# A change to a kernel

A Trainium2 kernel in Tile. Each change is traced through the code before it is run; then its result is given, and at the end why.

## The inputs

From the reference program:

~~~python
D_MODEL = 1024
BATCH = 1
SEQ = 512
DEPTH = 1
HEAD_DIM = 64
A_HEADS = 6
A_BRANCHES = ((128, 1), (512, 4), (2048, 16))
B_HEADS = 4
B_KEY_DIM = 32
B_VAL_DIM = 64
B_GATE_RANK = 16
B_GATE_TAU = 16.0
B_CHUNK = 16
C_HEADS = 6
C_BLOCK = 256
C_TOPK = 3
C_QCHUNK = 16
REL_BUCKETS = 32
REL_MAX_DIST = 2048
D_FF = 4 * D_MODEL
EPS = 1e-6
NEG_INF = -1e30
A_WIDTH = A_HEADS * HEAD_DIM
B_QK = B_HEADS * B_KEY_DIM
B_WIDTH = B_HEADS * B_VAL_DIM
C_WIDTH = C_HEADS * HEAD_DIM
MIX_WIDTH = A_WIDTH + B_WIDTH + C_WIDTH
IN_SIZES = (A_WIDTH, A_WIDTH, A_WIDTH, B_QK, B_QK, B_WIDTH, B_WIDTH, B_GATE_RANK, C_WIDTH, C_WIDTH, C_WIDTH)
IN_WIDTH = sum(IN_SIZES)
kernel_name = "hybrid_dilated_gla_moba_block"
_drawn_inputs = setup_inputs
def setup_inputs(seed: int = 0) -> dict:
    key = jax.random.key(seed)
    ks = jax.random.split(key, 14)
    f32 = jnp.float32
    nrm = lambda k, shape, s: (jax.random.normal(k, shape, f32) * s)
    return {
        "x": nrm(ks[0], (BATCH, SEQ, D_MODEL), 1.0),
        "norm1_w": 1.0 + nrm(ks[1], (DEPTH, D_MODEL), 0.02),
        "w_in": nrm(ks[2], (DEPTH, D_MODEL, IN_WIDTH), D_MODEL ** -0.5),
        "gla_w_a2": nrm(ks[3], (DEPTH, B_GATE_RANK, B_QK), B_GATE_RANK ** -0.5),
        "gla_b_a": nrm(ks[4], (DEPTH, B_QK), 0.1),
        "gla_norm_w": 1.0 + nrm(ks[5], (DEPTH, B_WIDTH), 0.02),
        "w_out": nrm(ks[6], (DEPTH, MIX_WIDTH, D_MODEL), MIX_WIDTH ** -0.5),
        "norm2_w": 1.0 + nrm(ks[7], (DEPTH, D_MODEL), 0.02),
        "w_ff1": nrm(ks[8], (DEPTH, D_MODEL, D_FF), D_MODEL ** -0.5),
        "w_ff2": nrm(ks[9], (DEPTH, D_FF, D_MODEL), D_FF ** -0.5),
        "rel_bias": nrm(ks[10], (REL_BUCKETS, A_HEADS + C_HEADS), 0.2),
        "final_norm_w": 1.0 + nrm(ks[11], (D_MODEL,), 0.02),
    }
def setup_inputs(seed=0):
    import zlib
    import numpy as np
    out = dict(_drawn_inputs(seed))
    spreads = {}
    factors = {'norm1_w': 3.58,
     'gla_b_a': 4.015,
     'gla_norm_w': 8.0,
     'norm2_w': 10.307,
     'final_norm_w': 8.026,
     'rel_bias': 3.944}
    for name, (base, spread) in spreads.items():
        noise = np.random.default_rng([zlib.crc32(name.encode()), seed]).standard_normal(out[name].shape)
        drawn = base * np.exp(spread * noise) if base else spread * noise
        out[name] = __import__('jax').numpy.asarray(drawn.astype(out[name].dtype))
    for name, factor in factors.items():
        out[name] = (out[name] * factor).astype(out[name].dtype)
    return out
~~~

## The kernel

This version passes the check below. Parts that the changes do not touch are left out, as marked.

~~~python
import math
from contextlib import ExitStack
import numpy as np
import concourse.bass as bass
import concourse.tile as tile
from concourse import mybir
from concourse._compat import with_exitstack
F32 = mybir.dt.float32
F32R = mybir.dt.float32r
I32 = mybir.dt.int32
AF = mybir.ActivationFunctionType
OP = mybir.AluOpType
AX = mybir.AxisListType
S = 512
D = 1024
KT = D // 128
NT = S // 128
NB = S // 128
EPS = 1e-6
BIG = 1e30
LEVELS = (64, 32, 16, 8, 4, 2, 1)
KBS = ((2,), (1, 3), (0,))
KO = (3, 4, 0, 1, 2, 5, 6, 7)
TAU = 1.0 / 16.0
LC, LT, LW, LN, WARM = 1.0, 0.5, 1.0, 0.0, 9
SWITCH = 0.2
BIGS, SLOTS, WPAIRS = 25, 52, 5
NC = 4
O_ORDER = (0, 1, 3, 5, 2, 4, 6)
PRODUCTS = ((0, "X", True, ((0, 0),)), (1, "Y", True, ((0, 0),)), (3, "Z", True, ((1, 1),)), (5, "Z", False, ((0, 1),)),
            (2, "X", False, ((0, 1),)), (4, "X", False, ((1, 1),)), (6, "X", False, ((1, 0),)))
class Op:
    def __init__(self, eng, method, args, kw):
        self.eng, self.method, self.args, self.kw = eng, method, args, kw
        self.out = args[0]
        outs = [args[0]]
        inner = [a for a in list(args[1:]) + [v for k, v in kw.items() if k != "accum_out"] if isinstance(a, bass.AP)]
        if kw.get("accum_out") is not None:
            outs.append(kw["accum_out"])
        if method == "tensor_tensor_reduce":
            outs.append(inner.pop())
        self.outs = [o.tensor.name for o in outs]
        self.ins = [a.tensor.name for a in inner] + (self.outs if "accum_op" in kw else [])
        n = 1
        for c in args[0].shape[1:]:
# ... lines 46 to 60 left out
        elif eng == "scalar":
            few = sum(a.shape[-1] == 1 and n > 4 for a in inner) + ("accum_out" in kw)
            self.cost = 0.09 + n / 1200 + 0.093 * few
        elif eng == "vector":
# ... lines 65 to 76 left out
    def __init__(self, name):
        self.name = name
    def __getattr__(self, method):
        return lambda *args, **kw: Op(self.name, method, args, kw)
class Any:
    def __init__(self, *ops, late=None):
        self.ops = ops
        self.late = late or {}
PE, ACT, DVE, POOL, SP = (Engine(n) for n in ("tensor", "scalar", "vector", "gpsimd", "sync"))
class Plan:
    LAT = 0.12
    def __init__(self, nc, resources):
        self.nc = nc
        self.clock = dict(tensor=0.0, scalar=0.0, vector=0.0, gpsimd=0.0, sync=0.0, dge=0.0, dma=0.0)
        self.ready = {}
        self.done = {}
        self.free = {k: [0.0] * n for k, n in resources.items()}
        self.streams = []
        self.now = 0.0
        self.mode = None
    def spawn(self, gen, prio=0):
        self.streams.append(dict(gen=gen, prio=prio, item=None, at=self.now, sent=None, n=len(self.streams)))
    def fire(self, key, t=None):
        self.done[key] = self.now if t is None else t
    def give(self, res):
        self.free[res].append(self.now)
    def start(self, op, at):
        return max([self.clock[op.eng], at] + [self.ready.get(n, 0.0) for n in op.ins])
    def issue(self, op, at):
        getattr(getattr(self.nc, op.eng), op.method)(*op.args, **op.kw)
        t = self.start(op, at)
        end = t + op.cost
        if op.mode:
            end += SWITCH * (self.mode not in (None, op.mode))
            self.mode = op.mode
        self.clock[op.eng] = end
        if op.method == "dma_start":
            if "accum_op" in op.kw:
                self.clock["dma"] = max(self.clock["dma"], end + 1.0) + op.size / op.rate
                end = self.clock["dma"] + 3.0
            else:
                self.clock["dge"] = max(self.clock["dge"], t) + 0.47
                self.clock["dma"] = max(self.clock["dma"], self.clock["dge"] + 0.65) + op.size / op.rate
                end = self.clock["dma"] + 2.0
        for n in op.outs:
            self.ready[n] = max(self.ready.get(n, 0.0), end + self.LAT)
        return end
    def best(self, st):
        def end(o):
            return self.start(o, st["at"]) + o.cost + st["item"].late.get(o.eng, 0.0)
        return min(st["item"].ops, key=end) if isinstance(st["item"], Any) else st["item"]
    def run(self):
        while self.streams:
            cand, moved = None, False
            for st in list(self.streams):
                while True:
# ... lines 133 to 141 left out
                    if isinstance(it, tuple):
# ... lines 143 to 147 left out
                        elif kind == "wait":
                            if key not in self.done:
                                break
                            st["at"] = max(st["at"], self.done[key])
                        else:
                            if not self.free[key]:
                                break
                            t = min(self.free[key])
# ... lines 156 to 165 left out
            if cand is None:
                if moved:
                    continue
                if self.streams:
                    raise RuntimeError("streams wait for ever")
                return
            t, _, _, st, o = cand
            end = 0.0
            for x in o if isinstance(o, list) else [o]:
                end = max(end, self.issue(x, t))
            st["item"], st["sent"] = None, end
@with_exitstack
def hybrid_block_kernel(ctx: ExitStack, tc: tile.TileContext, xT_d, x_d, w0_d, wv_d, wqk_d, wo_d, w1_d, w2_d,
                        nw_d, ba_d, wa2_d, gw_d, fw_d, rb_d, oh_d, cst_d, lm_d, out_d):
    nc = tc.nc
    consts = ctx.enter_context(tc.tile_pool(name="consts", bufs=1))
    wp = ctx.enter_context(tc.tile_pool(name="wp", bufs=BIGS))
    sp = ctx.enter_context(tc.tile_pool(name="sp", bufs=1))
    dr = ctx.enter_context(tc.tile_pool(name="dr", bufs=1, space=bass.MemoryType.DRAM))
    ps = ctx.enter_context(tc.tile_pool(name="ps", bufs=2, space=bass.MemoryType.PSUM))
    ctx.enter_context(tc.manual_schedule())
    BANKS = dict(mm=2, s=2, pt=2, o=1, g=1)
    plan = Plan(nc, dict(BANKS, raw=3, rawv=5, rawo=8, w=WPAIRS, big=BIGS, raw2=3, part=5, lev=4, xp=2))
    spawn, fire, give = plan.spawn, plan.fire, plan.give
    late = dict(copy=LC, tt=LT)
    def slot(name, dt=F32, shape=(128, 512)):
        return sp.tile(list(shape), dt, name=name, tag="slot", bufs=SLOTS)
    def big(name, dt=F32, shape=(128, 1024)):
        return wp.tile(list(shape), dt, name=name, tag="big", bufs=BIGS)
    def small(name, shape):
        return sp.tile(list(shape), F32, name=name, tag="small_" + "_".join(map(str, shape)), bufs=16 if shape[1] <= 2 else 3)
    def bank(tag, name):
        return ps.tile([128, 512], F32, name=name, tag=tag, bufs=BANKS[tag])
    def f32(ap):
        return ap.bitcast(F32)
    def copy(out, src):
        return Any(ACT.activation(out, src, AF.Copy), DVE.tensor_copy(out, src), late=dict(vector=late["copy"]))
    def tt(out, a, b, op, dve=None):
        return Any(DVE.tensor_tensor(out, a, b, op=op), POOL.tensor_tensor(out, a, b, op=op),
                   late=dict(vector=late["tt"] if dve is None else dve))
    nw = consts.tile([128, 2, KT], F32)
    nw2 = consts.tile([128, KT], F32)
    nnw = consts.tile([128, KT], F32)
    hsel = consts.tile([128, 4], F32)
    bav = consts.tile([128, 1], F32)
    ones = consts.tile([128, 128], F32)
    eps = consts.tile([128, 1], F32)
    rstd = consts.tile([128, NT], F32)
    nrstd = consts.tile([128, NT], F32)
    cst, smask, misc = slot("cst"), slot("smask"), slot("misc")
    ident, flip, bmask = cst[:, 0:128], cst[:, 128:256], cst[:, 256:512]
    rb, wa2, gw = misc[:, 0:128], misc[:, 128:256], misc[:, 256:512]
    lmask = slot("lmask", I32, (128, len(LEVELS), 64))
    oneh = [slot("oneh", shape=(128, 320)) for _ in range(2)]
    alT = slot("alT", shape=(128, 512))
    xT = [slot("xT") for _ in range(KT)]
    tab = dr.tile([12, 640], F32, name="tab")
    R, Rn8, ssx = slot("R"), slot("Rn8"), slot("ssx")
    xh = [slot("xh", F32R) for _ in range(KT)]
    xl = [slot("xl", F32R) for _ in range(KT)]
    w0 = []
    pieces = []
    loaded = {}
    VB = {}
    raws = {}
    def piece(key, src, n=1024):
        pieces.append((key, src, n))
    def fetch():
        for key, src, n in pieces:
            if key[0] == "x":
                yield SP.dma_start(xT[key[1]], src)
                fire(("x", key[1]))
                continue
            if key[0] == "x3":
                x3[key[1:]] = slot("x3")
                yield SP.dma_start(x3[key[1:]], src)
                continue
            if key == "o":
                yield from fetch_o()
                continue
            if key == "v":
                yield from fetch_v()
                continue
            yield ("take", "raw")
            yield ("take", "big")
            raw = raws[key] = big("wraw")
            yield SP.dma_start(raw[:, :n], src)
            fire(("raw", key))
    def parts(key, src, n=1024):
        yield ("take", "w")
        yield ("take", "big")
        yield ("take", "big")
        hi = big("wh", F32R)
        lo = big("wl", F32R)
        loaded[key] = (hi, lo)
        if key[0] == units[0]:
            for c in (slice(0, 512), slice(512, 1024)):
                yield ACT.activation(hi[:, c], src[:, c], AF.Copy)
            for c in (slice(0, 512), slice(512, 1024)):
                yield DVE.tensor_tensor(lo[:, c], src[:, c], f32(hi[:, c]), op=OP.subtract)
            fire(("w", key))
            return
        if key == ("0", 0):
            for c in (slice(0, 272), slice(272, n)):
                yield DVE.tensor_copy(hi[:, c], src[:, c])
        else:
            yield ACT.activation(hi[:, :n], src[:, :n], AF.Copy)
        fire(("wh", key))
        yield DVE.tensor_tensor(lo[:, :n], src[:, :n], f32(hi[:, :n]), op=OP.subtract)
        fire(("w", key))
    def give_w():
        give("w")
        give("big")
        give("big")
    def cut():
        for key, src, n in pieces:
            if key[0] in ("x", "x3"):
                continue
            if key == "v":
                yield from cut_v()
                yield ("prio", 3)
                continue
            if key == "o":
                yield from cut_o()
                continue
            yield ("wait", ("raw", key))
            yield from parts(key, raws.pop(key), n)
            give("raw")
            give("big")
    def v_plus(n, ip, t, q):
        yield POOL.dma_start(t, wv_d[q[1], 2 * q[0] + ip], accum_op=OP.add)
        VB[n, ip] = t
        fire(("vB", n, ip))
    def fetch_v():
        for n, q, more in ((0, (0, 0), None), (1, (1, 0), None), (3, (0, 0), (0, 1)), (5, (1, 1), None), (4, (0, 1), (1, 1))):
            for ip in range(2):
                yield ("take", "rawv")
                yield ("take", "big")
                VB[n, ip] = t = big("wraw")
                yield SP.dma_start(t, wv_d[q[1], 2 * q[0] + ip])
                if more:
                    spawn(v_plus(n, ip, t, more), 3)
                else:
                    fire(("vB", n, ip))
    def cut_v():
        for n, *_ in PRODUCTS:
            if n == 2:
                yield ("prio", 0.8)
            for ip in range(2):
                yield ("wait", ("vB", n, ip))
                t = VB[n, ip]
                yield from parts(("v", n, ip), t)
                if n in (3, 2):
                    spawn(v_plus(*((2, ip, t, (1, 1)) if n == 3 else (6, ip, t, (1, 0)))), 3)
# ... lines 320 to 322 left out
    def x_sums():
        def block(t, m):
            return t[:, m * 256:(m + 1) * 256]
        def parts_of(n, src, scaled=True):
            yield ("take", "xp")
# ... lines 328 to 339 left out
            fire(("xs", n))
        yield ("wait", ("xl", 7))
        yield ("take", "big")
        s = big("xs")
# ... lines 344 to 362 left out
    def o_plus(n, ip, t, qs):
        for q in qs:
            yield POOL.dma_start(t, wo_d[q[0], q[1], ip], accum_op=OP.add)
        VB["o", n, ip] = t
        fire(("oB", n, ip))
    def fetch_x3():
        for t in range(NT):
            if t % 2 == 0:
                yield ("wait", ("qk", 4 + t // 2))
            for half in range(2):
                x3[t, half] = slot("x3")
                yield SP.dma_start(x3[t, half], x_d[t * 128:(t + 1) * 128, half * 512:half * 512 + 512])
                fire(("x3", t, half))
    def fetch_o():
        for n, q, more in ((0, (0, 0), None), (1, (1, 0), None), (5, (1, 1), None), (4, (0, 1), ((1, 1),))):
            for ip in range(2):
                yield ("take", "rawo")
                yield ("take", "big")
                VB["o", n, ip] = t = big("wraw")
                yield SP.dma_start(t, wo_d[q[0], q[1], ip])
                if more:
                    spawn(o_plus(n, ip, t, more), 3)
                else:
                    fire(("oB", n, ip))
    def cut_o():
        for n in O_ORDER:
            if n == 6:
                yield ("prio", 0.4)
            for ip in range(2):
                yield ("wait", ("oB", n, ip))
                t = VB["o", n, ip]
                yield from parts(("o", n, ip), t)
                if n in (0, 3, 2):
                    m, q = {0: (3, (0, 1)), 3: (2, (1, 1)), 2: (6, (1, 0))}[n]
                    spawn(o_plus(m, ip, t, (q,)), 3)
                else:
                    give("rawo")
                    give("big")
            fire(("o cut", n))
    XS = {}
    units = [(i, c) for c in range(NC) for i in (1, 2)]
    quads = {}
    B = {}
    def quad_d(u, q, ip):
        return (w1_d if u[0] == 1 else w2_d)[u[1], q[0], q[1], ip]
# ... lines 408 to 422 left out
    def give_raw():
        give("big")
        give("raw2")
    def sums_ff(u, ip):
        def plus(t, q):
            yield POOL.dma_start(t, quad_d(u, q, ip), accum_op=OP.add)
        def add(a, b):
            yield DVE.tensor_tensor(a, a, b, op=OP.add)
        def made(n, t):
            B[u, n, ip] = t
            fire(("B", u, n, ip))
        def done(n):
            yield ("wait", ("cut", u, n, ip))
        def loaded_(n):
            yield ("wait", ("quad", u, n, ip))
            return quads[u, n, ip]
# ... lines 439 to 454 left out
        else:
# ... lines 456 to 477 left out
            else:
                yield from done(5)
                yield from plus(b22, (0, 1))
                made(4, b22)
        yield from done(2)
        yield from plus(t, (1, 0))
        made(6, t)
# ... lines 485 to 487 left out
    def give_after(u, n, ip):
        def stream():
            yield ("wait", ("cut", u, n, ip))
            give_raw()
        spawn(stream(), 0)
    def fewer():
        for _ in range(2):
            yield ("take", "w")
    def cut_ff():
        for u in units:
            for o, (n, *_) in enumerate(PRODUCTS):
# ... lines 499 to 506 left out
                    yield ("prio", 1.5 + o)
                for ip in range(2):
                    yield ("wait", ("B", u, n, ip))
                    yield from parts((u, n, ip), B[u, n, ip])
                    fire(("cut", u, n, ip))
                    if n in (1, 4, 6):
                        give_raw()
    def scaled_x(k):
        yield ("wait", ("x", k))
        for c in (slice(0, 256), slice(256, 512)) if k == 0 else (slice(0, 512),):
            yield ACT.activation(xh[k][:, c], xT[k][:, c], AF.Copy, scale=nw[:, 0, k:k + 1])
        fire(("xh", k))
        if k == 0:
            yield ("wait", ("wh", ("0", 0)))
        yield DVE.scalar_tensor_tensor(xl[k], xT[k], nw[:, 0, k:k + 1], f32(xh[k]), op0=OP.mult, op1=OP.subtract)
        fire(("xl", k))
        sq = ssx if k == 0 else slot("sq")
        if k:
            yield ("wait", ("ssx", k - 1))
        yield ACT.activation(sq, xT[k], AF.Square)
        if k:
            yield DVE.tensor_tensor(ssx, ssx, sq, op=OP.add)
        fire(("ssx", k))
    def newton(y, m, t):
        yield DVE.tensor_tensor(t, y, y, op=OP.mult)
        yield DVE.scalar_tensor_tensor(t, t, -0.5, m, op0=OP.mult, op1=OP.mult)
        yield DVE.scalar_tensor_tensor(y, t, 1.5, y, op0=OP.add, op1=OP.mult)
    def rsqrt(y, m, t):
        yield ACT.activation(y, m, AF.Ln)
        yield ACT.activation(y, y, AF.Exp, scale=-0.5)
        yield from newton(y, m, t)
    def load_small():
        yield ("wait", ("xh", 1))
        for t, d in ((cst, cst_d[:, 0:512]), (smask, cst_d[:, 512:1024]), (hsel, cst_d[:, 1024:1028]), (rb[:34, :12], rb_d),
                     (bav, ba_d), (wa2[:16], wa2_d)):
            yield POOL.dma_start(t, d)
        for i in range(2):
            yield POOL.dma_start(oneh[i][:34], oh_d[:, i * 320:(i + 1) * 320])
        fire("consts")
        spawn(bias_table(oneh), 1)
        yield POOL.dma_start(lmask, lm_d)
        yield POOL.dma_start(gw, bass.AP(tensor=gw_d.tensor, offset=gw_d.offset, ap=[[0, 128], [1, 256]]))
    def row_scale():
        yield ("wait", "first6")
# ... lines 551 to 554 left out
        yield [PE.matmul(rsp[:, 2 * t:2 * t + 2], ssx[:, t * 128:(t + 1) * 128], ones[:, :2], start=True, stop=True)
               for t in range(NT)]
        ss = small("ss", (128, NT))
        yield DVE.tensor_scalar(ss[:, :, None], rsp[:, :2 * NT].rearrange("p (t c) -> p t c", c=2)[:, :, :1], 1.0 / D, EPS,
                                op0=OP.mult, op1=OP.add)
        give("mm")
        yield ("wait", "consts")
        tmp = small("tmp4", (128, NT))
        yield from rsqrt(rstd, ss, tmp)
        yield DVE.tensor_scalar(nrstd, rstd, -1.0, None, op0=OP.mult)
# ... lines 565 to 570 left out
        yield PE.matmul(rps, ones, diag, start=True, stop=True)
# ... lines 572 to 577 left out
    def bias_table(oneh):
        yield ("wait", "R")
        for i in range(2):
            yield ("take", "s")
            vt = bank("s", "vt")
            yield PE.matmul(vt[:, :320], rb, oneh[i], start=True, stop=True)
            vals = slot("vals", shape=(12, 320))
            yield DVE.tensor_copy(vals, vt[:12, :320])
            give("s")
            yield POOL.dma_start(tab[:, i * 320:(i + 1) * 320], vals)
        fire("tab")
    vB = [slot(f"vB{i}", shape=(128, 2, 256)) for i in range(2)]
    vS = {}
    st = {}
    G = {}
    gated = [0, 0]
    mf, mh, ml = [None] * 4, [None] * 4, [None] * 4
    MS = {}
    def mix_out(k, src, res):
        i = KO.index(k)
        m = i % 4
        lo_, hi_ = src[:, :256], src[:, 256:]
        def parts_of(n, s):
            hi, lo = (x[m] for x in MS[n])
            yield ACT.activation(hi, s, AF.Copy)
            yield DVE.tensor_tensor(lo, s, f32(hi), op=OP.subtract)
            fire(("m", n, m))
        def blocks(n):
            if n in (2, 3):
                MS[n] = []
                for _ in range(2):
                    yield ("take", "big")
                    t = big("ms", F32R)
                    MS[n].append([t[:, j * 256:(j + 1) * 256] for j in range(4)])
            elif n not in MS:
                MS[n] = [[t[:, j] for t in [slot("ms", F32R, (128, 2, 256)) for _ in range(2)] for j in range(2)] for _ in range(2)]
        if i < 4:
            mf[m] = slot("mf")
            yield ACT.activation(mf[m], src, AF.Copy)
            give(res)
            fire(("mf", m))
            yield from blocks(0)
            yield from parts_of(0, mf[m][:, :256])
            yield ("prio", 2)
            yield ("wait", "late mix")
            yield from blocks(4)
            s = slot("md")[:, :256]
            yield DVE.tensor_tensor(s, mf[m][:, :256], mf[m][:, 256:], op=OP.subtract)
            yield from parts_of(4, s)
            return
        mh[m] = slot("mh", F32R)
        ml[m] = slot("ml", F32R)
        yield ACT.activation(mh[m], src, AF.Copy)
        fire(("m", 1, m))
        yield DVE.tensor_tensor(ml[m], src, f32(mh[m]), op=OP.subtract)
        fire(("m", 6, m))
        yield ("wait", ("mf", m))
        if m == 0:
            for n in (3, 2):
                yield from blocks(n)
            fire("late mix")
        else:
            yield ("wait", "late mix")
        yield from blocks(5)
        if m < 3:
            yield ("prio", 2)
        t = slot("md", shape=(128, 2, 256))
        s, f = t[:, 0], t[:, 1]
        yield DVE.tensor_tensor(s, mf[m][:, 256:], hi_, op=OP.subtract)
        yield from parts_of(3, s)
        yield DVE.tensor_tensor(s, s, mf[m][:, :256], op=OP.subtract)
        yield DVE.tensor_tensor(f, s, lo_, op=OP.add)
        give(res)
        yield from parts_of(5, f)
        yield from parts_of(2, s)
# ... lines 653 to 657 left out
    def first():
        for k in range(KT):
            yield ("wait", ("xh", k))
            yield ("wait", ("wh", ("0", k)))
            wh, wl = loaded.pop(("0", k))
            for i, (xx, ww) in enumerate(((xh[k], wh), (xl[k], wh), (xh[k], wl))):
                if i:
                    yield ("wait", (("xl", k), ("w", ("0", k)))[i - 1])
                kw = dict(start=(k == 0 and i == 0), stop=(k == KT - 1 and i == 2))
                yield ([PE.matmul(acc_v[t][:, :272], xx[:, t * 128:(t + 1) * 128], ww[:, :272], **kw) for t in range(NT)]
# ... lines 668 to 672 left out
    def gla():
# ... lines 674 to 689 left out
        yield PE.matmul(zps, wa2, alT, start=True, stop=True)
        ab = slot("ab")
        la = slot("la")
        yield ACT.activation(ab, zps, AF.Abs, bias=bav)
        yield DVE.tensor_scalar(la, zps, bav, 0.0, op0=OP.add, op1=OP.min)
# ... lines 695 to 697 left out
        yield DVE.tensor_tensor(kB, acc_k, R, op=OP.mult)
# ... lines 699 to 702 left out
        yield ACT.activation(ab, ab, AF.Exp, scale=-1.0)
        yield ACT.activation(ab, ab, AF.Ln, bias=1.0)
        yield DVE.tensor_tensor(la, la, ab, op=OP.subtract)
        b = slot("b")
        yield DVE.tensor_tensor_scan(b, smask, la, 0.0, op0=OP.mult, op1=OP.add)
# ... lines 708 to 712 left out
        for h in range(4):
            yield POOL.memset(attn[h], 0.0)
        for l0 in range(0, len(LEVELS), 2):
            pair = list(enumerate(LEVELS))[l0:l0 + 2]
# ... lines 717 to 723 left out
            for i, (li, L) in enumerate(pair):
                kq = lev.pop(li)
                for n in range(NB):
                    for h in range(4):
# ... lines 728 to 730 left out
                                             c.rearrange("p (m l) -> p m l", l=2 * L)[:, :, L:], start=True, stop=True))
            yield ops
            for i, (li, L) in enumerate(pair):
                give("lev")
                m = 64 // L
                mk = lmask[:, li, :].rearrange("p (m l) -> p m l", l=L)[:, None, :, :].to_broadcast([128, NB, m, L])
                for h, r in enumerate(("s", "s", "pt", "pt")):
                    o4 = attn[h].rearrange("p n (m l) -> p n m l", l=2 * L)[:, :, :, L:]
                    src = lp[h][:, i * 256:i * 256 + 256].rearrange("p (n m l) -> p n m l", n=NB, l=L)
                    if L >= 32:
                        for j in range(m):
                            rows = slice(2 * L * j, 2 * L * j + L)
                            yield ACT.activation(o4[rows, :, j], src[rows, :, j], AF.Copy)
                    else:
                        yield DVE.copy_predicated(o4, mk, src)
                    if li == pair[-1][0]:
                        give(r)
        fire("attn")
        yield ("wait", "carry")
# ... lines 750 to 769 left out
        for i in range(2):
# ... lines 771 to 773 left out
            yield ACT.activation(sq, of, AF.Square)
            m8, y8, t8 = (small(x, (128, 8)) for x in ("m8", "y8", "t8"))
            yield DVE.tensor_reduce(m8, sq.rearrange("p (g v) -> p g v", v=64), axis=AX.X, op=OP.add)
            yield DVE.tensor_scalar(m8, m8, 1.0 / 64.0, EPS, op0=OP.mult, op1=OP.add)
            yield from rsqrt(y8, m8, t8)
# ... lines 779 to 788 left out
        for li, L in enumerate(LEVELS):
# ... lines 790 to 807 left out
        yield ACT.activation(ek, ek, AF.Exp, scale=TAU)
        yield DVE.tensor_tensor(ek, kB, ek, op=OP.mult)
# ... lines 810 to 812 left out
        yield ACT.activation(eq, b, AF.Exp, scale=TAU)
        yield DVE.tensor_tensor(eq, qB, eq, op=OP.mult)
        qk = slot("qk")
        yield DVE.tensor_tensor(qk, qB, kB, op=OP.mult)
# ... lines 817 to 850 left out
    def attention():
        yield ("wait", "tab")
        yield ("wait", "attn")
        for p in range(6):
# ... lines 855 to 860 left out
            P = []
# ... lines 862 to 901 left out
    def turn(P, kbs, key):
        for qb in range(min(kbs), NB):
            yield ("wait", (*key, qb))
        yield ("take", "pt")
        pt = bank("pt", "ptp")
# ... lines 907 to 909 left out
        for kb in kbs:
            off[kb] = n
            for qb in range(kb, NB):
                ops.append(PE.transpose(pt[:, n:n + 128], P[qb][:, kb * 128:(kb + 1) * 128], flip))
                n += 128
        yield ops
# ... lines 916 to 920 left out
    def values():
        for ps_ in ((0, 1), (2, 3), (4,), (5,)):
# ... lines 923 to 932 left out
            for p, po in zip(ps_, pos):
                for kbs in KBS:
                    th = [st.pop(("th", p, e, kbs))[0] for e in range(2)]
                    n = 0
                    for kb in kbs:
                        w_ = slice(n, n + 512 - 128 * kb)
                        n = w_.stop
                        for e in range(2):
                            rows = slice(64 * e, 64 * e + 64)
                            v = vS[p // 3, kb][:, p % 3 * 128 + 64 * e:p % 3 * 128 + 64 * e + 64]
                            ops.append(PE.matmul(po[rows, 128 * kb:], v, th[e][:, w_], start=(kb == 2), stop=(kb == 0),
                                                 skip_group_check=True))
            yield ops
            for p, po, r in zip(ps_, pos, "og"):
                spawn(mix_out(p if p < 3 else p + 2, po, r), 1)
    def softmax(P, s, nb, key, last):
        mn, z, rz = (small(x, (128, 1)) for x in ("mn", "z", "rz"))
        yield DVE.tensor_tensor_reduce(P, s, nb, 1.0, 3e38, OP.add, OP.min, mn)
        if last:
            give(last)
        yield ACT.activation(P, P, AF.Exp, bias=mn, scale=-1.0, accum_out=z)
        yield DVE.reciprocal(rz, z)
        yield Any(DVE.tensor_scalar(P, P, rz, None, op0=OP.mult), ACT.activation(P, P, AF.Copy, scale=rz),
                  late=dict(vector=LN))
        fire(key)
    def turned(pt, n, off, kbs, key):
        th = slot("th")
        yield Any(ACT.activation(th[:, :n], pt[:, :n], AF.Copy), DVE.tensor_copy(th[:, :n], pt[:, :n]),
                  late=dict(vector=late["copy"]))
        give("pt")
        st["th", *key, kbs] = (th, off)
        fire(("th", *key, kbs))
    def dense(acc, w, ah, al, first, last, ks=range(8), cols=slice(0, 512), k0=0):
        wh, wl = w
        ks = list(ks)
        for i, k in enumerate(ks):
            w_ = slice((k0 + i) * 128, (k0 + i + 1) * 128)
            yield [PE.matmul(acc, ww[:, w_], xx[:, cols], start=(first and i + j == 0),
                             stop=(last and i == len(ks) - 1 and j == 2))
                   for j, (ww, xx) in enumerate(((wh, ah[k]), (wh, al[k]), (wl, ah[k])))]
    def v_out(n, q, acc):
        b_, targets = next((p[1], p[3]) for p in PRODUCTS if p[0] == n)
        blk, g = targets[0]
        t = 2 * blk + q
        if (g, t) not in vS:
            v = vS[g, t] = slot("v")
            yield ACT.activation(v, acc, AF.Copy, scale=rstd[:, t:t + 1])
            done = n == 6
        else:
            v = vS[g, t]
            yield DVE.scalar_tensor_tensor(v, acc, (nrstd if g else rstd)[:, t:t + 1], v, op0=OP.mult, op1=OP.add)
            done = True
        if n == 6:
            give("mm")
# ... lines 987 to 1051 left out
        st[p] = [(q2[:, 0], q2[:, 1])]
# ... lines 1053 to 1055 left out
    def k_out(p, acc):
        tk = slot("tk")
        yield DVE.tensor_tensor(tk, acc, R, op=OP.mult)
        give("mm")
        yield ("take", "big")
        k2 = big("k2", F32R, (128, 2, 512))
        yield copy(k2[:, 0], tk)
        yield DVE.tensor_tensor(k2[:, 1], tk, f32(k2[:, 0]), op=OP.subtract)
        yield ("wait", ("q", p))
        st[p].append((k2[:, 0], k2[:, 1]))
        fire(("qk", p))
    def qk_proj(p):
        for i, out in enumerate((q_out, k_out)):
            yield ("wait", ("w", ("qk", p, i)))
            yield ("take", "mm")
            acc = bank("mm", "qkps")
            yield from dense(acc, loaded.pop(("qk", p, i)), xh, xl, True, True)
            give_w()
            spawn(out(p, acc), 0.5)
    gates = []
    def gate(i):
        sg, rg = gates[i]
        y, d = (slot(x, shape=(128, 2, 256)) for x in ("y", "d"))
        yield ACT.activation(sg, sg, AF.Exp)
        yield ACT.activation(y, sg, AF.Ln, bias=1.0)
        yield ACT.activation(y, y, AF.Exp, scale=-1.0)
        yield DVE.scalar_tensor_tensor(d, sg, 1.0, y, op0=OP.add, op1=OP.mult)
        yield DVE.scalar_tensor_tensor(d, d, -2.0, y, op0=OP.add, op1=OP.mult)
        yield DVE.tensor_tensor(rg, d, rg, op=OP.mult)
        G[i] = rg.rearrange("p t c -> p (t c)")
        if len(G) == 2:
            fire("G")
    x3 = {}
    yf, Y = {}, {}
    def new(name, dt=F32):
        return slot(name, dt, (128, 2, 256))
    ssq = {}
    def square_sum(t, half, cols=slice(0, 512), more=False):
        q = small("ssq", (128, 1))
        second = t in ssq
# ... lines 1096 to 1120 left out
        yield DVE.scalar_tensor_tensor(tmp, y, y, m, op0=OP.mult, op1=OP.mult)
        yield DVE.scalar_tensor_tensor(y, tmp, -3.0, y, op0=OP.add, op1=OP.mult)
        st["inv", t] = y
    def x2_done(t, half):
        second = t in ssq
        yield from square_sum(t, half)
        if second:
            yield from inv_rms(t)
            y = st.pop(("inv", t))
            for hf in range(2):
                spawn(y_out(t, hf, y), 0.3)
    def o_add(n, q, acc):
        blk, half = next(p[3][0] for p in PRODUCTS if p[0] == n)
        t = 2 * blk + q
        yield ("wait", ("x3", t, half))
        yield DVE.tensor_tensor(x3[t, half], x3[t, half], acc, op=OP.subtract if n in (2, 4) else OP.add)
        if n in (1, 2, 4, 6):
            spawn(x2_done(t, half), 0.3)
        if n in (1, 5, 6):
            give({1: "s", 5: "pt", 6: "mm"}[n])
        else:
            fire(("oread", "Z" if n == 3 else "X", q))
    def y_out(t, half, y):
# ... lines 1144 to 1154 left out
        src = [pt[:, i * 128:(i + 1) * 128] for i in range(4)]
# ... lines 1156 to 1168 left out
        fire(("yf", t, half))
    def split(hi, lo, src):
        yield ACT.activation(hi, src, AF.Copy)
        yield DVE.tensor_tensor(lo, src, f32(hi), op=OP.subtract)
    def subtract(a, b, c):
        yield DVE.tensor_tensor(a, b, c, op=OP.subtract)
    def y_parts():
# ... lines 1176 to 1273 left out
    A = {}
    FIRST = dict(X=("s", "s"), Y=("pt", "pt"), Z=("mm", "mm"))
    TAGS = {1: dict(X=("mm", "mm"), Y=("pt", "pt"), Z=("s", "s")), 2: dict(X=("o", "g"), Y=("pt", "pt"), Z=("s", "s"))}
# ... lines 1277 to 1305 left out
        yield Any(ACT.activation(h, h, AF.Square), DVE.tensor_tensor(h, h, h, op=OP.mult), late=dict(vector=1.0))
# ... lines 1307 to 1309 left out
        def quad(j, tok):
            out = []
            for ip in range(2):
                yield ("wait", ("h", c, j, tok, ip))
                out.append(hq.pop((c, j, tok, ip)))
            return out
        def parts_of(n, src):
            for ip in range(2):
                yield ("take", "part")
                hi, lo = new("Ah", F32R), new("Al", F32R)
                yield from split(hi, lo, src[ip])
                A[c, n, ip] = (hi, lo)
                fire(("A", c, n, ip))
        def urgent(o):
            if c == NC - 1:
                yield ("prio", 1.4 + o)
# ... lines 1326 to 1350 left out
    def last_add(q, acc, cols, end):
        t = 2 + q
        yield DVE.tensor_tensor(x3[t, 0][:, cols], x3[t, 0][:, cols], acc[:, cols], op=OP.add)
        if end is None:
            fire("begun")
            return
        spawn(square_sum(t, 0, cols, not end), -1)
        if end:
            spawn(final(t, 0), -1)
            fire("last x")
# ... lines 1361 to 1376 left out
    def weighted(t, half):
        yield ("wait", "fw")
        if t < 2:
            fire(("xw", t))
            return
        yield ("wait", ("w", ((2, NC - 1), 6, 1)))
        st["xw", t] = xw = slot("xw")
        yield POOL.tensor_tensor(xw, x3[t, half], fw[:, half * 512:half * 512 + 512], op=OP.mult)
        fire(("xw", t))
# ... lines 1386 to 1405 left out
        yield ACT.activation(xw, xw, AF.Copy, scale=y)
        yield (SP if t < 3 else ACT).dma_start(out_d[ts, b], xw)
    fw = None
    def load_fw():
        nonlocal fw
        yield ("wait", ("cut", (2, NC - 1), 1, 1))
        yield ("take", "big")
        fw = big("fw")
        yield SP.dma_start(fw, bass.AP(tensor=fw_d.tensor, offset=fw_d.offset, ap=[[0, 128], [1, 1024]]))
        yield ACT.activation(fw, fw, AF.Copy, scale=-0.5)
        fire("fw")
    def ffn():
        def unit(u):
# ... lines 1419 to 1423 left out
            for o, (n, b_, first_, _) in enumerate(PRODUCTS):
                for q in range(2):
# ... lines 1426 to 1459 left out
                    if halves:
# ... lines 1461 to 1463 left out
                        for cols in (slice(0, 256), slice(256, 512)):
# ... lines 1465 to 1467 left out
                            for ip in range(2):
                                ah, al = A[c, n, ip]
                                wh, wl = loaded[u, n, ip]
                                yield [PE.matmul(to[:, cols], aa[:, i, ts], ww[:, i * 512 + cols.start:i * 512 + cols.stop],
                                                 start=(not cols.start and ip + i + j == 0), stop=(ip + i == 2 and j == 2),
                                                 skip_group_check=True)
                                       for i in range(2) for j, (aa, ww) in enumerate(((ah, wh), (al, wh), (ah, wl)))]
                            spawn(last_add(q, to, cols, cols.start > 0), -1)
                    elif layer == 1:
# ... lines 1477 to 1484 left out
    def main():
        yield from first()
        for p in range(2):
            yield from qk_proj(p)
        yield from v_proj()
        for p in range(2, 6):
            yield from qk_proj(p)
        yield from out_proj()
        yield from ffn()
    for k in range(KT):
        piece(("0", k), w0_d[k], 528)
        if k < KT - 1:
            piece(("x", k + 1), xT_d[k + 1])
    for p in range(2):
        for i in range(2):
            piece(("qk", p, i), wqk_d[2 * p + i])
    piece("v", None)
    for p in range(2, 6):
        for i in range(2):
            piece(("qk", p, i), wqk_d[2 * p + i])
    piece("o", None)
    def start():
        yield ACT.dma_start(nw, nw_d)
        yield SP.dma_start(xT[0], xT_d[0])
        fire(("x", 0))
        nc.scalar.preload_act_table_set("natural_log_exp_and_others")
        plan.clock["scalar"] += 1.3
        yield DVE.memset(ones, 1.0)
        yield DVE.memset(eps, EPS)
        for z in (rb, wa2, *oneh, alT):
            yield POOL.memset(z, 0.0)
        yield DVE.tensor_scalar(nw2, nw[:, 1], -0.5, None, op0=OP.mult)
        yield DVE.tensor_scalar(nnw, nw[:, 0], -1.0, None, op0=OP.mult)
        yield ("take", "mm")
        warm = bank("mm", "warm")
        for _ in range(WARM):
            yield PE.matmul(warm[:, :128], ones, ones, start=True, stop=True)
        give("mm")
    spawn(start(), 0)
    spawn(row_scale(), 0.5)
    spawn(load_small(), 3)
    spawn(load_fw(), 3)
# ... lines 1527 to 1535 left out
    spawn(values(), 0)
    plan.run()
def _bucket(n):
    n = np.maximum(n, 0)
    logv = np.log(np.maximum(n, 1).astype(np.float32) / 16).astype(np.float32) / np.float32(math.log(2048 / 16))
    large = np.minimum(16 + (logv * np.float32(16)).astype(np.int32), 31)
    return np.where(n < 16, n, large)
def _constants():
    d = 511 - np.arange(640)
# ... lines 1545 to 1560 left out
    for li, L in enumerate(LEVELS):
        i = np.array([x for x in range(128) if x // L % 2 == 1])
        j = np.arange(128)
        lm[:, li, :] = (j[:, None] // L % 2 == 0) & (j[:, None] // (2 * L) == i[None, :] // (2 * L))
    return oh, ind, cst, lm
def kernel(x, norm1_w, w_in, gla_w_a2, gla_b_a, gla_norm_w, w_out, norm2_w, w_ff1, w_ff2, rel_bias, final_norm_w):
    import concourse.bacc as _bacc
# ... lines 1568 to 1573 left out
    aq, ak, av, bq, bk, bv, br, ba, cq, ck, cv = np.split(
        wi, [384, 768, 1152, 1280, 1408, 1664, 1920, 1936, 2320, 2704], axis=1)
    def kt(w):
        return w.reshape(w.shape[0] // 128, 128, w.shape[1])
    w0 = kt(np.concatenate([bv, ba, bq, bk], axis=1))
    wv = np.stack([kt(np.concatenate([v, br[:, i * 128:(i + 1) * 128]], axis=1)).reshape(4, 2, 128, 512)
                   .transpose(0, 2, 1, 3).reshape(4, 128, 1024) for i, v in enumerate((av, cv))])
    def cols(w):
        m = w.shape[1] // 128
        return w.reshape(-1, 128, m, 128).transpose(2, 1, 0, 3)
    q_ = np.concatenate([cols(aq), cols(cq)])
    k_ = np.concatenate([cols(ak), cols(ck)])
    wqk = np.stack([q_, k_], axis=1).reshape(12, 128, 1024)
    wo = w_out[0].reshape(8, 128, 1024)[list(KO)].reshape(2, 2, 2, 128, 2, 512).transpose(0, 4, 1, 3, 2, 5).reshape(2, 2, 2, 128, 1024)
    w1 = w_ff1[0].reshape(2, 2, 2, 128, NC, 2, 512).transpose(4, 0, 5, 1, 3, 2, 6).reshape(NC, 2, 2, 2, 128, 1024)
    w2 = w_ff2[0].reshape(NC, 2, 2, 2, 128, 2, 512).transpose(0, 1, 5, 2, 4, 3, 6).reshape(NC, 2, 2, 2, 128, 1024)
    nw = np.stack([n.reshape(8, 128).T for n in (norm1_w, norm2_w)], axis=1)
    ins = dict(xT=x[0].T.reshape(8, 128, 512), x=x[0], w0=w0, wv=wv, wqk=wqk, wo=wo, w1=w1, w2=w2, nw=nw,
               ba=gla_b_a.reshape(128, 1), wa2=gla_w_a2[0], gw=gla_norm_w.reshape(1, 256), fw=final_norm_w.reshape(1, 1024),
               rb=np.concatenate([rel_bias, ind]), oh=oh, cst=cst, lm=lm)
    nc = _bacc.Bacc("TRN2", target_bir_lowering=False, num_devices=1)
    arrays, args = {}, []
    for name, arr in ins.items():
        arr = np.ascontiguousarray(arr)
        arrays[f"in_{name}"] = arr
        args.append(nc.dram_tensor(f"in_{name}", arr.shape, mybir.dt.from_np(arr.dtype), kind="ExternalInput").ap())
    args.append(nc.dram_tensor("out_0", (512, 1024), F32, kind="ExternalOutput").ap())
    with tile.TileContext(nc) as tc:
        hybrid_block_kernel(tc, *args)
    r = _run(nc, [arrays], core_ids=[0])
    return np.ascontiguousarray(r.results[0]["out_0"]).reshape(1, 512, 1024)
~~~

## The check

Each version is built for the chip and then run in the instruction-level simulator with its race detector on. The run must end, and the outputs must be finite and agree with the reference within bounds. A version can fail by a data race, a semaphore race, a deadlock, NaN or inf, wrong values, a read of memory that it has not written, or a refusal by the build. The simulator fills memory that was never written with NaN and refuses most reads of bytes that still belong to an earlier tile. Tile gives a tile its slot at its first write; tiles of one tag take their slots in the order in which the code first writes them, while other ready work may be reordered; a deadlock over slots is found when the kernel is built. The race detector takes semaphore waits and drains, with what follows from them, as order. Queue order serves between TensorE's matmuls and transposes, except in the row-tile case below; on another engine it does not order a compute instruction's write after an earlier compute instruction's read, whatever the distance. It also counts as data races, when nothing orders them, two engines on one PSUM bank and 32-partition quadrant, reads included; two matmuls from different row tiles of one tiling mode into one bank and quadrant; and two Pool instructions in which different Q7 cores both read or both write the same 16 partitions, the cores being counted from each operand's start partition. A wait on an engine's compute instruction covers its earlier compute instructions. Most reads of SBUF or PSUM bytes last written under another tensor's name are refused, padding included.

## Change 1, to the kernel above

~~~diff
--- before.py
+++ after.py
@@ -22,7 +22,7 @@
 KBS = ((2,), (1, 3), (0,))
 KO = (3, 4, 0, 1, 2, 5, 6, 7)
 TAU = 1.0 / 16.0
-LC, LT, LW, LN, WARM = 1.0, 0.5, 1.0, 0.0, 9
+LC, LT, LW, LN, WARM = 1.0, 0.5, 1.0, 0.0, 6
 SWITCH = 0.2
 BIGS, SLOTS, WPAIRS = 25, 52, 5
 NC = 4
@@ -175,8 +175,8 @@
                 end = max(end, self.issue(x, t))
             st["item"], st["sent"] = None, end
 @with_exitstack
-def hybrid_block_kernel(ctx: ExitStack, tc: tile.TileContext, xT_d, x_d, w0_d, wv_d, wqk_d, wo_d, w1_d, w2_d,
-                        nw_d, ba_d, wa2_d, gw_d, fw_d, rb_d, oh_d, cst_d, lm_d, out_d):
+def hybrid_block_kernel(ctx: ExitStack, tc: tile.TileContext, xT_d, x_d, w0n_d, w0_d, wv_d, wqk_d, wo_d, w1_d, w2_d,
+                        ba_d, wa2_d, gw_d, fw_d, rb_d, oh_d, cst_d, lm_d, out_d):
     nc = tc.nc
     consts = ctx.enter_context(tc.tile_pool(name="consts", bufs=1))
     wp = ctx.enter_context(tc.tile_pool(name="wp", bufs=BIGS))
@@ -249,7 +249,11 @@
             yield ("take", "raw")
             yield ("take", "big")
             raw = raws[key] = big("wraw")
-            yield SP.dma_start(raw[:, :n], src)
+            if key == ("0", 0):
+                yield ACT.dma_start(raw[:, :288], w0n_d)
+                yield ACT.dma_start(raw[:, 288:544], w0_d[0][:, 272:528])
+            else:
+                yield SP.dma_start(raw[:, :n], src)
             fire(("raw", key))
     def parts(key, src, n=1024):
         yield ("take", "w")
@@ -266,8 +270,14 @@
             fire(("w", key))
             return
         if key == ("0", 0):
-            for c in (slice(0, 272), slice(272, n)):
-                yield DVE.tensor_copy(hi[:, c], src[:, c])
+            halves = (slice(0, 272), slice(0, 272)), (slice(272, 528), slice(288, 544))
+            for c, s in halves:
+                yield DVE.tensor_copy(hi[:, c], src[:, s])
+            fire(("wh", key))
+            for c, s in halves:
+                yield DVE.tensor_tensor(lo[:, c], src[:, s], f32(hi[:, c]), op=OP.subtract)
+            fire(("w", key))
+            return
         else:
             yield ACT.activation(hi[:, :n], src[:, :n], AF.Copy)
         fire(("wh", key))
@@ -289,7 +299,14 @@
                 yield from cut_o()
                 continue
             yield ("wait", ("raw", key))
-            yield from parts(key, raws.pop(key), n)
+            raw = raws.pop(key)
+            if key == ("0", 0):
+                yield DVE.tensor_copy(nw, raw[:, 272:288].rearrange("p (c k) -> p c k", c=2))
+                fire("nw")
+            yield from parts(key, raw, n)
+            if key == ("0", 0):
+                yield DVE.tensor_scalar(nw2, nw[:, 1], -0.5, None, op0=OP.mult)
+                yield DVE.tensor_scalar(nnw, nw[:, 0], -1.0, None, op0=OP.mult)
             give("raw")
             give("big")
     def v_plus(n, ip, t, q):
@@ -513,12 +530,14 @@
                         give_raw()
     def scaled_x(k):
         yield ("wait", ("x", k))
+        yield ("wait", "nw")
         for c in (slice(0, 256), slice(256, 512)) if k == 0 else (slice(0, 512),):
             yield ACT.activation(xh[k][:, c], xT[k][:, c], AF.Copy, scale=nw[:, 0, k:k + 1])
         fire(("xh", k))
         if k == 0:
             yield ("wait", ("wh", ("0", 0)))
-        yield DVE.scalar_tensor_tensor(xl[k], xT[k], nw[:, 0, k:k + 1], f32(xh[k]), op0=OP.mult, op1=OP.subtract)
+        for c in (slice(0, 256), slice(256, 512)) if k == 0 else (slice(0, 512),):
+            yield DVE.scalar_tensor_tensor(xl[k][:, c], xT[k][:, c], nw[:, 0, k:k + 1], f32(xh[k][:, c]), op0=OP.mult, op1=OP.subtract)
         fire(("xl", k))
         sq = ssx if k == 0 else slot("sq")
         if k:
@@ -536,7 +555,8 @@
         yield ACT.activation(y, y, AF.Exp, scale=-0.5)
         yield from newton(y, m, t)
     def load_small():
-        yield ("wait", ("xh", 1))
+        yield ("wait", ("xh", 2))
+        yield POOL.tensor_copy(misc[:1, 255:256], xh[2][:1, :1].bitcast(F32))
         for t, d in ((cst, cst_d[:, 0:512]), (smask, cst_d[:, 512:1024]), (hsel, cst_d[:, 1024:1028]), (rb[:34, :12], rb_d),
                      (bav, ba_d), (wa2[:16], wa2_d)):
             yield POOL.dma_start(t, d)
@@ -737,7 +757,7 @@
                 for h, r in enumerate(("s", "s", "pt", "pt")):
                     o4 = attn[h].rearrange("p n (m l) -> p n m l", l=2 * L)[:, :, :, L:]
                     src = lp[h][:, i * 256:i * 256 + 256].rearrange("p (n m l) -> p n m l", n=NB, l=L)
-                    if L >= 32:
+                    if L >= 16:
                         for j in range(m):
                             rows = slice(2 * L * j, 2 * L * j + L)
                             yield ACT.activation(o4[rows, :, j], src[rows, :, j], AF.Copy)
@@ -946,12 +966,21 @@
             for p, po, r in zip(ps_, pos, "og"):
                 spawn(mix_out(p if p < 3 else p + 2, po, r), 1)
     def softmax(P, s, nb, key, last):
-        mn, z, rz = (small(x, (128, 1)) for x in ("mn", "z", "rz"))
+        mn = small("mn", (128, 1))
+        p, side, qb = key
+        if ("z", p, qb) not in st:
+            st["z", p, qb] = small("z", (128, 2)), small("rz", (128, 2))
+        z, rz = st["z", p, qb]
         yield DVE.tensor_tensor_reduce(P, s, nb, 1.0, 3e38, OP.add, OP.min, mn)
         if last:
             give(last)
-        yield ACT.activation(P, P, AF.Exp, bias=mn, scale=-1.0, accum_out=z)
-        yield DVE.reciprocal(rz, z)
+        yield ACT.activation(P, P, AF.Exp, bias=mn, scale=-1.0, accum_out=z[:, side:side + 1])
+        fire(("z", *key))
+        yield ("wait", ("z", p, 1 - side, qb))
+        if ("rz", p, qb) not in plan.done:
+            fire(("rz", p, qb))
+            yield DVE.reciprocal(rz, z)
+        rz = rz[:, side:side + 1]
         yield Any(DVE.tensor_scalar(P, P, rz, None, op0=OP.mult), ACT.activation(P, P, AF.Copy, scale=rz),
                   late=dict(vector=LN))
         fire(key)
@@ -1504,8 +1533,9 @@
             piece(("qk", p, i), wqk_d[2 * p + i])
     piece("o", None)
     def start():
-        yield ACT.dma_start(nw, nw_d)
-        yield SP.dma_start(xT[0], xT_d[0])
+        plan.clock["dge"] = -0.6
+        for i in range(2):
+            yield SP.dma_start(xT[0][:, i * 256:i * 256 + 256], xT_d[0][:, i * 256:i * 256 + 256])
         fire(("x", 0))
         nc.scalar.preload_act_table_set("natural_log_exp_and_others")
         plan.clock["scalar"] += 1.3
@@ -1513,8 +1543,6 @@
         yield DVE.memset(eps, EPS)
         for z in (rb, wa2, *oneh, alT):
             yield POOL.memset(z, 0.0)
-        yield DVE.tensor_scalar(nw2, nw[:, 1], -0.5, None, op0=OP.mult)
-        yield DVE.tensor_scalar(nnw, nw[:, 0], -1.0, None, op0=OP.mult)
         yield ("take", "mm")
         warm = bank("mm", "warm")
         for _ in range(WARM):
@@ -1588,7 +1616,7 @@
     w1 = w_ff1[0].reshape(2, 2, 2, 128, NC, 2, 512).transpose(4, 0, 5, 1, 3, 2, 6).reshape(NC, 2, 2, 2, 128, 1024)
     w2 = w_ff2[0].reshape(NC, 2, 2, 2, 128, 2, 512).transpose(0, 1, 5, 2, 4, 3, 6).reshape(NC, 2, 2, 2, 128, 1024)
     nw = np.stack([n.reshape(8, 128).T for n in (norm1_w, norm2_w)], axis=1)
-    ins = dict(xT=x[0].T.reshape(8, 128, 512), x=x[0], w0=w0, wv=wv, wqk=wqk, wo=wo, w1=w1, w2=w2, nw=nw,
+    ins = dict(xT=x[0].T.reshape(8, 128, 512), x=x[0], w0n=np.concatenate([w0[0][:, :272], nw.reshape(128, 16)], axis=1), w0=w0, wv=wv, wqk=wqk, wo=wo, w1=w1, w2=w2,
                ba=gla_b_a.reshape(128, 1), wa2=gla_w_a2[0], gw=gla_norm_w.reshape(1, 256), fw=final_norm_w.reshape(1, 1024),
                rb=np.concatenate([rel_bias, ind]), oh=oh, cst=cst, lm=lm)
     nc = _bacc.Bacc("TRN2", target_bir_lowering=False, num_devices=1)
~~~

### Trace

1. Hunks in order.
   - WARM goes from 9 to 6 (bank "mm").
   - The signature drops `nw_d` and adds `w0n_d`.
   - `fetch` loads piece ("0",0) with two ACT DMAs into `raw[:, :288]` and `raw[:, 288:544]`.
   - `parts` has a branch for that key, with source columns 0:272 and 288:544.
   - `cut` copies `raw[:, 272:288]` to `nw`, then makes `nw2` and `nnw`.
   - `scaled_x` waits for "nw" and writes `xl[0]` in halves.
   - `load_small` waits for xh 2 and copies one element into `misc[:1, 255:256]`.
   - `gla` uses ACT copies for L=16.
   - `softmax` shares `z` and `rz` (tag small_128_2) between two sides.
   - `start` splits the xT[0] load and loses the nw work.
   - The host builds `w0n`.

2. Argument order. `ins` now runs xT, x, w0n, w0, wv, wqk, wo, w1, w2, ba, wa2, gw, fw, rb, oh, cst, lm, then out. The signature lists the same sequence, so nothing is shifted. `w0n` has 272+16 = 288 columns, equal to `raw[:, :288]`. `w0_d[0][:, 272:528]` is 256 columns, equal to 288:544.

3. Does nw come out in the right layout? `nw.reshape(128, 16)` flattens (128,2,8), so the column is c*8+k. `rearrange("p (c k) -> p c k", c=2)` inverts that. The write into `hi` maps 0:272 to 0:272 and 272:528 to 288:544, skipping the 16 norm columns, and `lo` uses the same pairs. `first` reads `ww[:, :272]`, which `parts` fills. Columns 544:1024 of raw are not read by this branch. Closed.

4. Can `nnw` or `nw2` be read before they are traced? The printed users are left out in part, but `x_sums` begins its printed second half after `("wait", ("xl", 7))`. xl 7 needs x 7, which `fetch` issues after piece ("0",6). With raw=3, piece ("0",3) already needs the `give("raw")` for ("0",0), and that line stands after both `tensor_scalar` yields. The order holds by `give("raw")`.

5. `scaled_x`: `nw` is read by ACT after `fire("nw")`, which follows the issue of the DVE copy. That copy waits for ("raw", ("0",0)), fired after both ACT DMAs. There is no circle: the DMAs need only "raw" and "big". The halves 0:256 and 256:512 cover all of `xl[0]`.

6. `misc[:1, 255:256]` is the last column of `wa2` in partition 0. Does the xh value stay there? `wa2[:16]` is loaded later in the same stream from the (16,128) gate weight and covers partition 0, columns 128:256. The earlier Pool memset of `wa2` and this copy both start at partition 0, so the same Q7 core serves partition 0. Tile orders the write after write. The value is overwritten.

7. L=16 copies: m = 4, j = 0, 1, 2, 3 gives rows 0:16, 32:48, 64:80, 96:112. The mask selects `j // 16 % 2 == 0` within the same 32-block, which is exactly those rows for column block j. In the pair (16, 8), `give(r)` runs only for L=8, so no bank is released early. Same values as the predicated copy.

8. Space. Slots take 52×2048 = 106496 bytes and big 25×4096 = 102400, together 208896 of about 212992. At a 32-byte rounding, the printed consts are about 800, small_128_1 is 512, the (128,4) and (128,8) tags 192 together, and small_128_2 is 512: about 2016 of the 4096 left. Unseen tags cannot be added. No sign of overflow.

9. `softmax`, key. `turn` waits `(*key, qb)` and `values` pops `("th", p, e, kbs)`, so the key is (p, e, qb) and `1 - side` is valid. Does the mutual wait hang? Side 0 waits for ("z", p, 1, qb) after its own `give(last)`, if it has a `last`, so this wait holds no bank back. The attention body that starts these streams is left out. `turn` waiting on their keys indicates that they are spawned separately. No hang shows.

10. `softmax`, `z`. Each side writes one column, then fires. The reciprocal reads both columns after both fires, each of which follows the issue of its exp. `z` is fully written first.

11. `softmax`, `rz`. The lines are `if ("rz", p, qb) not in plan.done:`, `fire(("rz", p, qb))`, then `yield DVE.reciprocal(rz, z)`. Is the reciprocal issued before the other side's normalization? `fire` only writes `done`. The yielded reciprocal becomes that stream's item, a candidate that `run` may postpone. The other side, on waking, finds the key in `plan.done`, skips the block and yields `tensor_scalar(P, P, rz, ...)` or `ACT.activation(..., scale=rz)` at once. There is no wait between them.

12. Could timing still keep the order? `start` uses `self.ready.get(n, 0.0)`. An unwritten `rz` has no entry and so holds nothing back. Suppose side 1's exp ends at time E. The reciprocal reads `z`, ready at E + 0.12, so it starts at max(vector clock, E+0.12). Side 0's P was ready earlier. Its stream time is raised only to `done[("z", p, 1, qb)]`, presumably near E, because the lines that set `now` are left out. Its normalization may then start at about E on ACT or DVE, before the reciprocal. If DVE is busy past E+0.12 and the normalization is still picked for DVE, both start at the vector clock. `cand` is unpacked as `t, _, _, st, o`, so t seems to be compared first, and an earlier spawned side 0 could even win the tie.

13. Does issuing the reciprocal on the first pass save it? It becomes a candidate only after side 1's exp has been issued, with a start after that exp's end, while other engines usually have earlier work. Any such pick gives another pass, in which side 0 wakes. There are 6×4 = 24 pairs (p, qb), so at least one inversion is likely. The exact selection rule in `run` is left out and could still avert it.

14. Consequence of an inversion: the normalization is traced before any write of that `rz` tile. Tile derives dependencies from the traced order, so it would not make this read wait for a later write. `rz` has no slot contents of its own yet. The bytes are unwritten or belong to an earlier small_128_2 tile, a refused read.

15. Remaining: WARM=6 only shortens a matmul loop into a bank that is not read. The two SP DMAs fill `xT[0]` before `fire(("x", 0))`. `plan.clock["dge"] = -0.6` changes estimates only. A changed order could alter slot pressure over the 52 slots, which the printed lines do not settle.

16. Weighing: the loads, column maps and L=16 copies hold. The one fault that the code leaves open is `fire(("rz", p, qb))` before the reciprocal is issued, which lets the partner read `rz` unwritten. It depends on the plan's choices but is favoured by its timing model. The forecast is a refused read of unwritten or foreign bytes in `rz`, with a pass still possible if the hidden selection always takes the reciprocal first.

Verdict before the run: it reads memory that it has not written, or goes out of bounds (chance of passing: 36 in 100).

### Result

The version read memory that it had not written, or went out of bounds.

~~~text
RuntimeError: Attempt to read data for sbuf tensor rz_1119 (id: 206) accessed memory that's uninitialized
~~~

## Trying a fix

Step 11 names the fault. The tile `rz_1119` is an `rz` of `softmax`: `fire(("rz", p, qb))` precedes the issue of the reciprocal, so the partner's normalization is traced first. The partner must wait for an event fired after `DVE.reciprocal(rz, z)` has been issued.

~~~diff
--- before.py
+++ after.py
@@ -981,4 +981,6 @@
             fire(("rz", p, qb))
             yield DVE.reciprocal(rz, z)
+            fire(("rz made", p, qb))
+        yield ("wait", ("rz made", p, qb))
         rz = rz[:, side:side + 1]
         yield Any(DVE.tensor_scalar(P, P, rz, None, op0=OP.mult), ACT.activation(P, P, AF.Copy, scale=rz),
~~~

The first side still claims the reciprocal, and both sides now pass only after its issue, so Tile sees the write of `rz` before either read. The claimant waits on nothing after its claim, so no circle arises. Tag small_128_2 has 16 slots, or 8 pairs of `z` and `rz`; more open pairs could deadlock, and a shifted order could press the other slots. Both look less likely than a pass. Chance of passing: 83 in 100.

The patched version passed the check.

The pass confirms that `rz` was read ahead of its reciprocal and that 16 slots suffice; the message names the tile, not the reader. The patch cures the fault and gives up only an invalid early issue. "The partner must wait" is too strong: each side could instead take the reciprocal of its own column, at the cost of the shared instruction. "The claimant waits on nothing after its claim" is not exact: it too reaches the new wait, but by then it has fired that key itself. The new wait was not tested without the rest of the change, nor the patched version run on a chip.

## Why change 1 failed

The deciding rule comes from the code: an `Op` is emitted when the plan issues it, and a later write is no source for an earlier read. Before the change each stream had an `rz` of its own, and it went on to its normalization only once its yielded reciprocal had been issued.

A chip would be harmed as well: by the code, probabilities would be scaled by whatever the slot held (not run).

The trace in hindsight. The forecast was right. Step 11 decided it by separating `fire` from the issue of the reciprocal; steps 12 to 14 carried it to the unwritten read, and they hold in that.

Steps 12 and 13 rested on left-out lines of `run`: the tie by t and "at least one inversion is likely" were guesses. The result settles that at least one reader of `rz` came first. The two-way wait of step 9 relied on the unseen `attention` body; the patched version keeps that wait, so it does not hang. The loads, column maps, L=16 copies and space of steps 2 to 8 also stand in the patched version. Step 8 recounts to 2016 of 4096 bytes for the printed tags.

To carry over. When two generator streams of a planner come to share one result, check that the partner's read is not issued before the producing instruction, for example because the partner waits for an event fired after that issue. A flag set before the `yield` may claim the work, but it does not put the partner's read after it.
